# A change to a kernel

A Trainium2 kernel in raw Bass. Each change is traced through the code before it is run; then its result is given, and at the end why.

## The inputs

From the reference program:

~~~python
D_MODEL = 1024
BATCH = 1
SEQ = 1024
DEPTH = 1
DEC_BATCH = 8
DEC_SEQ = 4
PAST_LEN = 256
PAGE_SIZE = 128
HEAD_DIM = 64
W_FOX = D_MODEL // 4
W_NSA = D_MODEL // 4
W_HG = D_MODEL // 2
H_FOX = W_FOX // HEAD_DIM
H_NSA = W_NSA // HEAD_DIM
DK_HG = 128
DV_HG = 128
H_HG = W_HG // DV_HG
N_NSA_BRANCH_KV = 6
P_IN = 3 * W_FOX + H_FOX + W_NSA + N_NSA_BRANCH_KV * HEAD_DIM + 3 * H_NSA + 2 * H_HG * DK_HG + 2 * W_HG
Q_BLOCK = 128
FOX_FGATE_BIAS = 4.0
CMP_LEN = 32
CMP_STRIDE = 16
CMP_HIDDEN = 128
SLC_LEN = 64
SLC_TOPN = 16
N_LOCAL_FORCED = 2
WINDOW = 512
N_BUCKETS = 32
MAX_DIST = 128
HG_CHUNK = 64
N_EXPERTS = 16
N_GROUPS = 4
E_PER_GROUP = N_EXPERTS // N_GROUPS
TOPK = 2
D_EXPERT = 256
ALPHA = (2 * DEPTH) ** 0.25
BETA = (8 * DEPTH) ** -0.25
EPS = 1e-5
NEG = -1e30
BIG = 1e30
TINY = 1e-30
F32 = jnp.float32
kernel_name = 'hybrid_fox_nsa_hgrn2_grouped_moe_step'
~~~

The reference program's inputs, by name, type and shape:

~~~text
x_prompt: float32 [1, 1024, 1024]
x_sample: float32 [8, 4, 1024]
cache_fox_kv: float32 [1, 20, 128, 2, 4, 64]
cache_fox_logf: float32 [1, 20, 128, 4]
cache_nsa_kv: float32 [1, 20, 128, 4, 64]
state_nsa_win: float32 [1, 8, 256, 2, 64]
state_hgrn: float32 [1, 8, 4, 128, 128]
page_table: int32 [8, 2]
ln_in_g: float32 [1024]
ln_in_b: float32 [1024]
w_in: float32 [1, 1024, 3472]
b_in: float32 [1, 3472]
hg_lb_logits: float32 [1, 512]
hg_norm_g: float32 [1, 128]
nsa_cmp_w1: float32 [1, 2, 32, 64, 128]
nsa_cmp_w2: float32 [1, 2, 128, 64]
nsa_cmp_pe: float32 [1, 2, 32, 64]
rel_bias_table: float32 [32, 4]
w_out: float32 [1, 1024, 1024]
ln1_g: float32 [1, 1024]
ln1_b: float32 [1, 1024]
router_w: float32 [1024, 16]
router_bias: float32 [16]
exp_w1: float32 [1, 16, 1024, 256]
exp_w3: float32 [1, 16, 1024, 256]
exp_w2: float32 [1, 16, 256, 1024]
ln2_g: float32 [1, 1024]
ln2_b: float32 [1, 1024]
~~~

## The kernel

This version passes the check below. Parts that the changes do not touch are left out, as marked.

~~~python
import math
from contextlib import ExitStack
import numpy as np
import concourse.bass as bass
from concourse import mybir
F32 = mybir.dt.float32
I32 = mybir.dt.int32
ALU = mybir.AluOpType
ACT = mybir.ActivationFunctionType
AXX = mybir.AxisListType.X
P = 128
D = 1024
NC = D // P
SEQ = 1024
DB, DS = 8, 4
NS = DB * DS
NTOK = SEQ + NS
NT = 9
PAST, PAGE = 256, 128
NP = PAST // PAGE
H, HD = 4, 64
WIN, NCMP, NCMPS = 512, 63, 15
# ... lines 23 to 31 left out
GROUPS = (range(0, 3), range(3, 6), range(6, 9))
# ... lines 33 to 36 left out
SLCW, WINW = 1151, 767
STRIPW = SLCW + WINW
SK = PAST + NS
SKC = SK + NCMPS
def rows(t):
    return P if t < 8 else NS
# ... lines 43 to 45 left out
def shape_constants():
    parts, at = [], 0
    def put(name, a):
        nonlocal at
        full = np.zeros((P, a.shape[1]), np.float32)
# ... lines 51 to 55 left out
    put("ident", np.eye(P))
# ... lines 57 to 62 left out
    q_of, bk = i // 32, i % 32
# ... lines 64 to 85 left out
    put("tiles", np.tile(np.arange(TILES) * 1.0, (P, 1)))
# ... lines 87 to 90 left out
    for n, m_ in enumerate(LEVELS):
# ... lines 92 to 94 left out
    oh = np.zeros((33, STRIPW), np.float32)
    for w in range(SLCW):
        d = 1023 - w
        oh[bucket(d) if d >= 0 else 32, w] = 1
    for w in range(WINW):
        d = 639 - w
        oh[bucket(d) if 0 <= d < WIN else 32, SLCW + w] = 1
    return fl, lv.reshape(P, 8 * P), oh, np.full((1, H), MASKED, np.float32)
shape_constants()
CW = sum(w for _, w in CONST.values())
# ... lines 105 to 107 left out
        self.sems, self.count, self.at = {}, {}, {}
# ... lines 109 to 119 left out
class Engine:
# ... lines 121 to 124 left out
    def at(self, event):
        key, n = self.ev.known[event] if self.ev.known else ("counting", 1)
        return self.ev.sem(key), n
    def own(self):
        return self.ev.sem(self.last), self.ev.count[self.last]
    def done(self, *events):
        self.last = self.key
        return self.ev.add(self.key, 1, events)
    def moved(self, key, event=None):
        return self.ev.add(key, 16, [event or key])
    def free(self, ring):
        n, depth = self.jobs.get(ring, -1) + 1, len(self.banks[ring])
        return self.at(("drained", ring, n - depth) if n >= depth else "consts_in")
    def emptied(self, ring):
        return self.at(("drained", ring, self.jobs[ring]))
    def bank(self, ring):
        n = self.jobs[ring] = self.jobs.get(ring, -1) + 1
        return self.banks[ring][n % len(self.banks[ring])]
    def filled(self, ring, *events):
        return self.done(("filled", ring, self.jobs[ring]), *events)
    def full(self, ring):
        return self.at(("filled", ring, self.jobs.get(ring, -1) + 1))
    def job(self, ring):
        return self.bank(ring)
    def drained(self, ring, *events):
        return self.done(("drained", ring, self.jobs[ring]), *events)
# ... lines 151 to 153 left out
        return program(nc, ctx, t_in, t_out, known)
def program(nc, ctx, I, O_, known):
    ev = Events(nc, ctx, known)
    arena = ctx.enter_context(nc.sbuf_tensor("arena", [P, 53200], F32))
# ... lines 158 to 164 stand in the diff
        def take(self, n, *shape, dt=F32):
            a = arena[:, self.at:self.at + n]
            self.at += n
            assert self.at <= 53200, self.at
            if dt is not F32:
                a = a.bitcast(dt)
            if len(shape) == 1:
                a = a.rearrange("p (a b) -> p a b", a=shape[0])
            if len(shape) == 2:
                a = a.rearrange("p (a b c) -> p a b c", a=shape[0], b=shape[1])
            return a
    def skew(base, offset, *dims):
        return bass.AP(base.tensor, base.offset + offset, [list(base.ap[0])] + [list(d) for d in dims])
    z = Zone(0)
    consts = z.take(CW)
    C = {n: consts[:, a:a + w] for n, (a, w) in CONST.items()}
    ident, ones = C["ident"], C["ones"]
# ... lines 182 to 197 left out
    xT = z.take(NC * NTOK, NC)
    W = [z.take(4096, NC) for _ in range(2)]
    W_nkvg = Zone(z.at - 8192).take(NC * 400, NC)
    X1 = Zone(tail - NT * D).take(NT * D, NT)
    z = Zone(body)
    Q4 = z.take(4 * NTOK, 4)
    QT, oTs = Q4[:, :, 0:SEQ], Q4[:, :, SEQ:]
    zp = Zone(z.at)
    bcolq, b_fkv, b_nkvg = z.take(2 * H, 2), z.take(512), z.take(400)
    shared = z.at
    b_v, lvmask, reset, bcol, ebl = z.take(512), z.take(1024, 8, dt=I32), z.take(NTOK), z.take(20), z.take(16)
    hk, hb, ke = (z.take(NTOK) for _ in range(3))
# ... lines 210 to 217 stand in the diff
    V, AT, ATs, Sall, KeT = z.take(NT * P, NT), z.take(SEQ, 8), z.take(NS), z.take(9 * P, 9), z.take(9 * P, 9)
    S0, VM = z.take(DB * P, DB), z.take(DB * P, DB)
    assert z.at <= tail, (z.at, tail)
    z = Zone(shared)
# ... lines 222 to 228 left out
    strip_s, strip_w = [z.take(1024) for _ in range(2)], [z.take(640) for _ in range(2)]
    cumf, foxdiag = [z.take(1024) for _ in range(2)], [z.take(SEQ, 8) for _ in range(2)]
    S = [[z.take(1024) for _ in range(2)] for _ in range(2)]
    PT = [z.take(1024, 8) for _ in range(2)]
    Sw = [[zc.take(640), zc.take(64)] for _ in range(2)]
# ... lines 234 to 250 left out
    Ss = [zl.take(SK) for _ in range(4)]
    PTs = [z.take(3 * P, 3) for _ in range(4)]
# ... lines 253 to 262 left out
    rs, rb, rm, r1, r2, slot = (zr.take(NT * NE, NT) for _ in range(6))
# ... lines 264 to 269 left out
    hid, hT = [zx.take(FE) for _ in range(2)], [zx.take(2 * P, 2) for _ in range(2)]
    eb = [zx.take(FE) for _ in range(2)]
    xg = [zx.take(D, NC) for _ in range(2)]
    zy = Zone(body + 4 * NTOK + NT * D)
    xgT = [zy.take(D, NC) for _ in range(2)]
    ysb = [zy.take(D, 2) for _ in range(2)]
# ... lines 276 to 285 left out
    PAIRS = [(h, i, kinds) for h in range(H) for i in range(8) for kinds in (("fox", "slc"), ("win", "cmp"))]
    def unit_keys(kind, i):
        if kind == "cmp":
            return 0, min(8 * i + 7, NCMP), 1
        first = max(0, i - 4) if kind == "win" else 0
        return first * P, (i + 1 - first) * P, i + 1 - first
    def score_chunks(i, kinds):
        return [(j, a, min(512, unit_keys(kind, i)[1] - a)) for a in (0, 512) for j, kind in enumerate(kinds) if a < unit_keys(kind, i)[1]]
    def bias_pieces(h, i, kind, a, n):
        first, L, _ = unit_keys(kind, i)
        if kind == "fox":
# ... lines 297 to 299 left out
        if kind == "cmp":
            return [(0, n, skew(strip_s[h % 2], 896 - P * i + 31, [16, n]))]
        strip, off = (strip_s, 896 - P * i) if kind == "slc" else (strip_w, WIN - P * i)
        return [(0, n, strip[h % 2][:, off + first + a:off + first + a + n])]
    def least(i, kind, j):
        return 3 + 4 * j + sum(len(bias_pieces(0, i, kind, a, n)) for k, a, n in score_chunks(i, (kind,)))
# ... lines 306 to 314 left out
    x_rows = nc.dram_tensor("x_rows", (SLOTS, D), F32, kind="Internal").ap()
    y_rows = nc.dram_tensor("y_rows", (SLOTS, D), F32, kind="Internal").ap()
    block = ctx.enter_context(nc.Block())
    def bcast(src, n):
        return bass.AP(src.tensor, src.offset, [[0, P], [1, n]])
    def after(k, n):
        return not isinstance(k, int) or k >= n
    def load_rows(e, k, b):
        e.dma_start(xg[b], x_rows[bass.ds(k * P, P)].rearrange("p (c n) -> p c n", c=NC)).then_inc(msem[f"x{b}_loaded"], 16)
    def expert_of(e, k):
        at = bass.ds(k, 1)
        expert = e.value_load(ek_int[0:1, at], min_val=0, max_val=NE - 1)
        half = e.value_load(par_int[0:1, at], min_val=0, max_val=2)
        fresh = e.value_load(change_int[0:1, at], min_val=0, max_val=1)
        return expert, half, fresh
    def load_expert(e, b, expert, half, fresh):
        one = bass.ds(expert, 1)
        for dst, src in ((Wgu[:, bass.ds(half * NC, NC), 0:FE], I["exp_w1"]), (Wgu[:, bass.ds(half * NC, NC), FE:], I["exp_w3"]),
                         (Wd[:, bass.ds(half * 2, 2), :], I["exp_w2"])):
            e.dma_start(dst, src[0, one].rearrange("e (c p) f -> p (e c) f", p=P), cond=fresh).then_inc(msem[f"w{b}_loaded"], 16)
    @block.sync
    def _(e):
        E = Engine(ev, e, "sync")
        xp, xs = I["x_prompt"][0], I["x_sample"].rearrange("b t d -> (b t) d")
        for t in range(NT):
            e.dma_start(X1[:rows(t), t, :], xp[t * P:(t + 1) * P] if t < 8 else xs).then_inc(*E.moved(f"x{t}_in"))
            if t == 2:
                e.dma_start(ln_g, bcast(I["ln_in_g"], D)).then_inc(*E.moved("ln_in"))
                e.dma_start(ln_b, bcast(I["ln_in_b"], D)).then_inc(*E.moved("ln_in"))
                e.dma_start(consts, I["consts"]).then_inc(*E.moved("consts_in"))
                e.dma_start(tab33[0:32, :], I["rel_bias_table"]).then_inc(*E.moved("tab_in"))
                e.dma_start(tab33[32:33, :], I["masked_row"]).then_inc(*E.moved("tab_in"))
                e.dma_start(onehot[0:33, :], I["bucket_rows"]).then_inc(*E.moved("tab_in"))
        def load_w(k):
            if k >= 2:
                e.wait_ge(*E.at(("w_in used", k - 2)))
            dst = W_nkvg if k == 6 else W[k % 2]
            for a, c, n in w_blocks[k]:
                e.dma_start(dst[:, :, a:a + n], w_view[:, :, c:c + n]).then_inc(*E.moved(f"w{k % 2}_in", ("w_in", k)))
        load_w(0)
        b = I["b_in"][0]
        e.dma_start(b_v, bcast(b[HI:HI + 512], 512)).then_inc(*E.moved("hgrn_in"))
        e.dma_start(lvmask, I["level_masks"].rearrange("p (a b) -> p a b", a=8)).then_inc(*E.moved("hgrn_in"))
        e.dma_start(bcol[:, 0:8], b[HQ:HQ + 1024].rearrange("(h p) -> p h", p=P), allow_slow_non_contiguous=True).then_inc(*E.moved("hgrn_in"))
        e.dma_start(bcol[:, 8:12], b[HG:HG + 512].rearrange("(h p) -> p h", p=P), allow_slow_non_contiguous=True).then_inc(*E.moved("hgrn_in"))
        e.dma_start(bcol[:, 12:13], I["hg_norm_g"][0].rearrange("(p a) -> p a", a=1), allow_slow_non_contiguous=True).then_inc(*E.moved("hgrn_in"))
        e.dma_start(bcolq[0:64, 0, :], b[FQ:FQ + 256].rearrange("(h p) -> p h", p=HD), allow_slow_non_contiguous=True).then_inc(*E.moved("attn_in"))
        e.dma_start(bcolq[64:128, 0, :], b[NQ:NQ + 256].rearrange("(h p) -> p h", p=HD), allow_slow_non_contiguous=True).then_inc(*E.moved("attn_in"))
# ... lines 363 to 371 stand in the diff
        for h in range(H):
            if h:
                e.wait_ge(*E.at(("hgrn done", h - 1)))
            e.dma_start(S0, I["state_hgrn"][0, :, h].rearrange("b d v -> d b v")).then_inc(*E.moved("s0_in", ("s0", h)))
            load_w(2 + h)
        load_w(6)
        e.dma_start(w2[:, :, 0:64], I["nsa_cmp_w2"][0].rearrange("k x d -> x k d")).then_inc(*E.moved("cmp_in"))
# ... lines 379 to 390 stand in the diff
        e.dma_start(w1c[0:64], I["nsa_cmp_w1"][0, 0].rearrange("l d x -> d l x")).then_inc(*E.moved("cmp_in"))
        e.dma_start(w1c[64:128], I["nsa_cmp_w1"][0, 1].rearrange("l d x -> d l x")).then_inc(*E.moved("cmp_in"))
        e.wait_ge(*E.at(("w_in used", 6)))
        e.dma_start(pt_sb[0:1, :], I["page_table"].rearrange("b j -> (b j)").rearrange("(a n) -> a n", a=1)).then_inc(*E.moved("table_in"))
# ... lines 395 to 402 left out
        for n in range(DB * NP):
            page = page_of(n)
            bb, jj = n // NP, n % NP
            e.dma_start(Nc[:, bb, jj, :], nkp[bass.ds(page, 1)].rearrange("a p x -> p (a x)")).then_inc(*E.moved("cache_in"))
            e.dma_start(LFc[:, bb, jj, :], lfp[bass.ds(page, 1)].rearrange("a p x -> p (a x)")).then_inc(*E.moved("cache_in"))
        for bb in range(DB):
            e.dma_start(Wc[:, bb], I["state_nsa_win"][0, bb].rearrange("(j p) k d -> p j (k d)", p=P)).then_inc(*E.moved("cache_in"))
        for h in range(2, H):
            e.wait_ge(*E.at(("strips used", h - 2)))
            load_strips(h)
        e.wait_ge(*E.at("prompt attention done"))
        e.wait_ge(*E.at("kv_out"))
        for n in range(DB * NP):
            bb, jj = n // NP, n % NP
            e.dma_start(Fc[:, bb, jj, :], kvp[bass.ds(page_of(n), 1)].rearrange("a p x -> p (a x)")).then_inc(*E.moved(f"fox{bb // 2}_in"))
        e.wait_ge(*E.at("sample attention done"))
# ... lines 419 to 422 left out
        for t in range(NT):
            e.dma_start(X[:rows(t), t, :], x_spill[:rows(t), t * D:(t + 1) * D]).then_inc(*E.moved(f"xres{t}_in"))
        e.dma_start(ln_g, bcast(I["ln1_g"][0], D)).then_inc(*E.moved("ln1_in"))
        e.dma_start(ln_b, bcast(I["ln1_b"][0], D)).then_inc(*E.moved("ln1_in"))
        e.wait_ge(*E.at("projected out"))
        e.dma_start(rw, I["router_w"].rearrange("(c p) n -> p c n", p=P)).then_inc(*E.moved("router_in"))
        e.dma_start(rbias, bcast(I["router_bias"], NE)).then_inc(*E.moved("router_in"))
        e.wait_ge(*E.at("x1 normalised"))
        e.dma_start(ln_g, bcast(I["ln2_g"][0], D)).then_inc(*E.moved("ln2_in"))
        e.dma_start(ln_b, bcast(I["ln2_b"][0], D)).then_inc(*E.moved("ln2_in"))
# ... lines 433 to 435 left out
        e.wait_ge(*E.at("rows scattered"))
# ... lines 437 to 455 left out
        for t in range(NT):
            e.wait_ge(*E.at(("y normalised", t)))
            e.dma_start(yp[t * P:(t + 1) * P] if t < 8 else ys, X[:rows(t), t, :]).then_inc(*E.moved("y_out"))
        e.wait_ge(*E.at("y_out"))
    @block.tensor
    def _(e):
        E = Engine(ev, e, "tensor")
        E.banks = banks
# ... lines 464 to 491 stand in the diff
            e.wait_ge(*E.free("act"))
            bk = E.bank("act")
            for c in range(NC):
                last = mm(bk[:, 0:n], W[k % 2][:, c, m * P:(m + 1) * P], xT[:, c, a:a + n], start=c == 0, stop=c == NC - 1)
            last.then_inc(*E.filled("act", ("w_in used", k)))
        def project_values(h):
            for tiles in (range(0, 4), range(4, 8), range(8, 9)):
                e.wait_ge(*E.free("vec"))
                bk = E.bank("vec")
                for t in tiles:
                    r, o = rows(t), t % 4 * P
                    for c in range(NC):
                        last = mm(bk[:r, o:o + P], xT[:, c, t * P:t * P + r], W[h % 2][:, c, 3 * P:4 * P], start=c == 0, stop=c == NC - 1)
                last.then_inc(*E.filled("vec", ("w_in used", h)))
        def token_tile(t, w, width, k):
            r = rows(t)
            e.wait_ge(*E.free("vec"))
            bk = E.bank("vec")
            for c in range(NC):
                last = mm(bk[:r, 0:width], xT[:, c, t * P:t * P + r], w[:, c, 0:width], start=c == 0, stop=c == NC - 1)
            last.then_inc(*E.filled("vec", ("w_in used", k)))
        e.wait_ge(*E.at("xT by vec"))
        e.wait_ge(*E.at("xT by act"))
        for piece in pieces_of(0):
            project(*piece)
        for h in range(H):
# ... lines 518 to 539 left out
            for g in range(2):
                e.wait_ge(*E.free("act"))
                bk = E.bank("act")
                for c in range(4):
                    last = e.transpose(bk[:, c * P:(c + 1) * P], ke[:, (4 * g + c) * P:(4 * g + c + 1) * P], ident)
# ... lines 545 to 547 left out
            e.transpose(bk[:NS, 0:P], ke[:, SEQ:], ident).then_inc(*E.filled("act"))
# ... lines 549 to 589 left out
        def turn_keys(t):
# ... lines 591 to 593 left out
            for h in range(H):
                last = e.transpose(bk[0:64, h * P:(h + 1) * P], fkv[:, t, h * HD:(h + 1) * HD], ident)
            last.then_inc(*E.filled("act"))
        def turn_sparse_keys(t):
# ... lines 598 to 600 left out
            for j, a in enumerate((0, 64, 192)):
                last = e.transpose(bk[:, j * P:(j + 1) * P], nkvg[:, t, a:a + P], ident)
# ... lines 603 to 618 left out
        bk = E.bank("vec")
        e.transpose(bk[:, 0:32], pe_sb[0:32, :], ident[0:32, 0:32]).then_inc(*E.filled("vec"))
# ... lines 621 to 632 left out
        bk = E.bank("vec")
        mm(bk[:, 0:NCMP], w2d[:, 0:P], gx[:, 0:NCMP], start=True, stop=True).then_inc(*E.filled("vec"))
        e.wait_ge(*E.free("vec"))
        bk = E.bank("vec")
# ... lines 637 to 645 left out
        def scores(d):
            h, i, kinds = PAIRS[d]
            for j, a, n in score_chunks(i, kinds):
                kind = kinds[j]
# ... lines 650 to 654 left out
                mm(bk[:, 0:n], QT[s, h, i * P:(i + 1) * P], k[:, first + a:first + a + n], start=True, stop=True).then_inc(*E.filled("vec"))
        def transposes(d):
            h, i, kinds = PAIRS[d]
            e.wait_ge(*E.at(("probs", d)))
            for j, kind in enumerate(kinds):
                _, L, nb = unit_keys(kind, i)
# ... lines 661 to 667 left out
        def values(d):
# ... lines 669 to 672 left out
            if kinds[0] == "fox":
                e.wait_ge(*E.free("summed"))
# ... lines 675 to 679 left out
            else:
# ... lines 681 to 685 left out
                mm(bk[64:128, 0:P], VC[:n], pt[1][:n, 0, :], start=False, stop=True).then_inc(*E.filled("summed", ("values", d)))
        E.stage("attn")
        e.wait_ge(*E.at("KC ready"))
        e.wait_ge(*E.at("QT ready"))
        e.wait_ge(*E.at("KT by act"))
        e.wait_ge(*E.at("KT by vec"))
# ... lines 692 to 704 left out
        e.wait_ge(*E.at("prompt attention done"))
# ... lines 706 to 719 left out
        for b in range(DB):
            e.wait_ge(*E.at(f"fox{b // 2}_in"))
# ... lines 722 to 728 left out
        bk = E.bank("vec")
        for j, src in enumerate((fkv8[:NS, 0:P], fkv8[:NS, P:2 * P], nkvg8[:NS, 64:192], nkvg8[:NS, 256:384])):
# ... lines 731 to 735 left out
        bk = E.bank("vec")
# ... lines 737 to 743 left out
        bk = E.bank("vec")
        mm(bk[:, 0:SKC], TX, C["s_onehot"], start=True, stop=True).then_inc(*E.filled("vec"))
        e.wait_ge(*E.free("vec"))
        bk = E.bank("vec")
# ... lines 748 to 760 left out
        bk = E.bank("vec")
        mm(bk[:, 0:120], w2d[:, 0:P], gx[:, 0:120], start=True, stop=True).then_inc(*E.filled("vec"))
        e.wait_ge(*E.free("vec"))
        bk = E.bank("vec")
# ... lines 765 to 767 left out
        e.wait_ge(*E.at("sample keys by act"))
        e.wait_ge(*E.at("sample cmp ready"))
        e.wait_ge(*E.free("vec"))
        bk = E.bank("vec")
# ... lines 772 to 784 left out
        bk = E.bank("vec")
# ... lines 786 to 788 left out
        for k in range(4):
# ... lines 790 to 796 left out
            else:
                last = e.transpose(bk[:NCMPS, 0:P], Ss[k][:, 0:NCMPS], ident)
# ... lines 799 to 801 left out
        bk = E.bank("vec")
# ... lines 803 to 811 left out
        bk = E.bank("vec")
# ... lines 813 to 822 left out
        e.wait_ge(*E.at("sample attention done"))
        e.wait_ge(*E.at(("hgrn done", H - 1)))
        e.wait_ge(*E.at("wo_in"))
        def turn_x1(t):
            e.wait_ge(*E.at(("x1", t)))
            r = rows(t)
            for half in range(2):
                ring = "act" if half else "vec"
                e.wait_ge(*E.free(ring))
                bk = E.bank(ring)
                for c in range(4):
                    last = e.transpose(bk[:, c * P:c * P + r], X[:r, t, (4 * half + c) * P:(4 * half + c + 1) * P], ident[:r, :r])
                last.then_inc(*E.filled(ring, ("x1 read", t)))
        for t in range(NT):
            r = rows(t)
            for half in range(2):
                e.wait_ge(*E.free("vec"))
                bk = E.bank("vec")
                for c in range(NC):
                    src = oTh[:, c - 4, t * P:t * P + r] if c >= 4 else QT[:, c, t * P:t * P + r] if t < 8 else oTs[:, c, :]
                    last = mm(bk[:r], src, Wo[:, c, half * 512:(half + 1) * 512], start=c == 0, stop=c == NC - 1)
                last.then_inc(*E.filled("vec", "projected out"))
            if t in (5, 8):
                for x in GROUPS[t // 3 - 1]:
                    turn_x1(x)
        for t in GROUPS[-1]:
            turn_x1(t)
        e.wait_ge(*E.at("x1T by act"))
        e.wait_ge(*E.at("x1T by vec"))
        e.wait_ge(*E.at("router_in"))
        e.wait_ge(*E.free("vec"))
        bk = E.bank("vec")
        for t in range(NT):
            r = rows(t)
# ... lines 857 to 861 left out
        bk = E.bank("vec")
# ... lines 863 to 868 left out
        def turn_rows(k, b):
# ... lines 870 to 873 left out
            for half in range(2):
                for c in range(4):
                    last = e.transpose(xt_bank[half][:, c * P:(c + 1) * P], xg[b][:, 4 * half + c, :], ident)
                last.then_inc(msem["xt_filled"], 1)
        def turn_hidden(k, b):
            e.wait_ge(msem["hidden_done"], k + 2)
            e.wait_ge(msem["ht_done"], k + 1)
            e.transpose(ht_bank[:, 0:P], hid[b][:, 0:P], ident)
            e.transpose(ht_bank[:, P:2 * P], hid[b][:, P:2 * P], ident).then_inc(msem["ht_filled"], 1)
        def gate_up(k, b, w4):
            half = e.value_load(par_int[0:1, bass.ds(k, 1)], min_val=0, max_val=2)
# ... lines 885 to 889 left out
            for c in range(NC):
                w = Wgu[:, bass.ds(half * NC + c, 1), :].rearrange("p a n -> p (a n)")
                last = mm(gu_bank[b], xgT[b][:, c, :], w, start=c == 0, stop=c == NC - 1)
            last.then_inc(msem["gu_filled"], 1)
        def down(k, b):
            half = e.value_load(par_int[0:1, bass.ds(k, 1)], min_val=0, max_val=2)
            e.wait_ge(msem["ht_done"], k + 2)
            for o, done in enumerate(("y_by_act", "y_by_vec")):
                e.wait_ge(msem[done], k + 1)
                for f in range(2):
                    w = Wd[:, bass.ds(half * 2 + f, 1), o * 512:(o + 1) * 512].rearrange("p a n -> p (a n)")
# ... lines 901 to 922 left out
    def _(e):
        E = Engine(ev, e, "scalar")
        E.banks = banks
        act = e.activation
        def rsqrt_of_variance(tag, between=lambda g: None):
            E.stage(tag)
            for g, tiles in enumerate(GROUPS):
                r = rstd[:, tiles[0]:tiles[-1] + 1]
                e.wait_ge(*E.at(("variances", tag, g)))
                act(r, r, ACT.Ln).then_inc(*E.done())
                e.wait_ge(*E.own())
                act(r, r, ACT.Exp, scale=-0.5).then_inc(*E.done(("rstd", tag, g)))
                between(g)
        def transposed(dst, tag, tiles=range(NT)):
            for t in tiles:
                r = rows(t)
# ... lines 939 to 962 stand in the diff
        def projected(k, m, third):
            a, n = third
            e.wait_ge(*E.full("act"))
            bk = E.job("act")
            if k < H:
                dst = (HQs, HZ, HY)[m][k % 2]
                act(dst[:, a:a + n], bk[:, 0:n], ACT.Identity, bias=bcol[:, 4 * m + k:4 * m + k + 1]).then_inc(*E.drained("act", ("projected", k, m)))
                return
            w = min(n, SEQ - a)
            last = act(QT[:, m, a:a + w], bk[:, 0:w], ACT.Identity, bias=bcolq[:, 1, m:m + 1], scale=-HD ** -0.5)
            if w < n:
                last.then_inc(*E.done())
                last = act(QTs[:, m, :], bk[:, w:n], ACT.Identity, bias=bcolq[:, 0, m:m + 1], scale=HD ** -0.5)
            last.then_inc(*E.drained("act", "QT ready"))
        def softplus(h):
# ... lines 978 to 980 left out
            act(ke, ke, ACT.Exp, scale=-1.0).then_inc(*E.done())
            e.wait_ge(*E.own())
            act(ke, ke, ACT.Ln, bias=1.0).then_inc(*E.done(("softplus", h)))
        for n, piece in enumerate(pieces_of(0)):
# ... lines 985 to 992 stand in the diff
            oraw = hz
            if h:
                e.wait_ge(*E.at(("hgrn done", h - 1)))
            if h == H - 1:
                e.wait_ge(*E.at("bcolq ready"))
            e.wait_ge(*E.at(("projected", h, 2)))
            act(hs, hy, ACT.Exp, scale=-1.0).then_inc(*E.done(("gate exp", h)))
# ... lines 1000 to 1013 left out
            for g in range(2):
                e.wait_ge(*E.full("act"))
                bk = E.job("act")
                e.copy(KeT[:, 4 * g:4 * g + 4, :], bk.rearrange("p (c n) -> p c n", c=4)).then_inc(*E.drained("act"))
            e.wait_ge(*E.full("act"))
            bk = E.job("act")
            e.copy(KeT[:NS, 8, :], bk[:NS, 0:P]).then_inc(*E.drained("act", ("KeT", h)))
            if h < H - 1:
                softplus(h + 1)
            for a, n in CHUNKS:
                e.wait_ge(*E.full("act"))
                bk = E.job("act")
                e.copy(oraw[:, a:a + n], bk[:, 0:n]).then_inc(*E.drained("act"))
# ... lines 1027 to 1031 left out
            for a, n in THIRDS:
                e.wait_ge(*E.full("act"))
                bk = E.job("act")
                act(lev[1][:, a:a + n], bk[:, 0:n], ACT.Ln, scale=1.0 / P, bias=eps_col[:, 0:1]).then_inc(*E.drained("act"))
            e.wait_ge(*E.own())
            act(lev[1], lev[1], ACT.Exp, scale=-0.5).then_inc(*E.done(("rrms", h)))
# ... lines 1038 to 1040 left out
        for t in range(8):
            e.wait_ge(*E.full("act"))
            bk = E.job("act")
            e.copy(KT[0:64, :, t * P:(t + 1) * P], bk[0:64].rearrange("p (c n) -> p c n", c=4)).then_inc(*E.drained("act", "KT by act"))
        e.wait_ge(*E.at("gate logits"))
        act(LF, tmp9[:, :, 0:4], ACT.Abs).then_inc(*E.done())
        act(GT, tmp9[:, :, 4:16], ACT.Exp, scale=-1.0).then_inc(*E.done("gate exps"))
        e.wait_ge(*E.own())
        act(LF, LF, ACT.Exp, scale=-1.0).then_inc(*E.done())
        e.wait_ge(*E.own())
        act(LF, LF, ACT.Ln, bias=1.0).then_inc(*E.done("fox softplus"))
        E.stage("p3")
        def gelu_exp(n, tag):
            e.wait_ge(*E.at((tag, "inner")))
            act(gu[:, 0:n], gu[:, 0:n], ACT.Exp, scale=-1.5957691216057308).then_inc(*E.done((tag, "exp")))
        gelu_exp(126, "cmp hidden")
# ... lines 1057 to 1062 stand in the diff
                for j, kind in enumerate(kinds):
                    _, L, nb = unit_keys(kind, i)
                    w = min(P, L)
                    for a in range(0, nb, 4):
                        k = min(4, nb - a)
# ... lines 1068 to 1071 left out
                        e.copy(turned_tiles(d)[j][:w, a:a + k, :], bk[:w, 0:k * P].rearrange("p (c n) -> p c n", c=k)).then_inc(*E.drained("turned", ("pt", d, j)))
            if it < n:
                h, i, kinds = PAIRS[it]
                for j, kind in enumerate(kinds):
                    _, L, _ = unit_keys(kind, i)
# ... lines 1077 to 1088 stand in the diff
            bk = E.job("act")
            e.copy(FKT[:, :, b, :], bk.rearrange("p (c n) -> p c n", c=2)).then_inc(*E.drained("act", "sample keys by act"))
        gelu_exp(240, "sample cmp hidden")
        for k in range(4):
            e.wait_ge(*E.at(("sample scores", k)))
            s = Ss[k][:, 0:(SK if k < 3 else NCMPS)]
            act(s, s, ACT.Exp, bias=sm[:, k:k + 1], accum_out=ss[:, k:k + 1]).then_inc(*E.done(("sample exp", k)))
        rsqrt_of_variance("ln1", lambda g: transposed(x1T, "x1T by act", GROUPS[g - 1] if g else ()))
        transposed(x1T, "x1T by act", GROUPS[-1])
        e.wait_ge(*E.at("router logits"))
        act(rs, rs, ACT.Exp, scale=-1.0).then_inc(*E.done("router exp"))
        def rows_turned(k, b):
# ... lines 1101 to 1103 left out
            e.copy(xgT[b][:, 0:4, :], xt_bank[0].rearrange("p (c n) -> p c n", c=4)).then_inc(msem["xt_by_act"], 1)
        def gate_exp(k, b):
# ... lines 1106 to 1108 left out
            act(eb[b], gu_bank[b][:, 0:FE], ACT.Exp, scale=-1.0).then_inc(msem["exp_done"], 1)
        def hidden_turned(k, b):
            e.wait_ge(msem["ht_filled"], k + 1)
            e.copy(hT[b], ht_bank[:, 0:2 * P].rearrange("p (c n) -> p c n", c=2)).then_inc(msem["ht_done"], 1)
        def output(k, b):
# ... lines 1114 to 1116 left out
            e.copy(ysb[b][:, 0, :], dn_bank[0]).then_inc(msem["y_by_act"], 1)
# ... lines 1118 to 1136 left out
        rsqrt_of_variance("ln2")
    @block.vector
    def _(e):
        E = Engine(ev, e, "vector")
        E.banks = banks
        tt, ts, stt, cp = e.tensor_tensor, e.tensor_scalar, e.scalar_tensor_tensor, e.tensor_copy
        def layer_norm(Xt, tag, loaded, name, between=lambda g: None):
            e.memset(mv, 1.0).then_inc(*E.done())
            def last_steps(g):
                e.wait_ge(*E.own())
                e.wait_ge(*E.at(("rstd", tag, g)))
                for t in GROUPS[g]:
                    r = rows(t)
                    stt(Xt[:r, t, :], Xt[:r, t, :], rstd[:r, t:t + 1], ln_b[:r], ALU.mult, ALU.add).then_inc(*E.done((name, t)))
            for g, tiles in enumerate(GROUPS):
                for t in tiles:
                    r = rows(t)
                    loaded(t)
                    for half in range(2):
                        e.bn_stats(stats[:r, t, 6 * half:6 * half + 6], Xt[:r, t, 512 * half:512 * half + 512]).then_inc(*E.done())
                    if g and t == tiles[0]:
                        last_steps(g - 1)
                e.wait_ge(*E.own())
                for t in tiles:
                    r = rows(t)
                    e.bn_aggr(mv[:r, t, :], stats[:r, t, :]).then_inc(*E.done())
                e.wait_ge(*E.own())
                ts(rstd[:, tiles[0]:tiles[-1] + 1], mv[:, tiles[0]:tiles[-1] + 1, 1], EPS, None, ALU.add).then_inc(*E.done(("variances", tag, g)))
                if g == 0:
                    e.wait_ge(*E.at(f"{tag}_in" if tag != "ln0" else "ln_in"))
                for t in tiles:
                    r = rows(t)
                    stt(Xt[:r, t, :], Xt[:r, t, :], mv[:r, t, 0:1], ln_g[:r], ALU.subtract, ALU.mult).then_inc(*E.done())
                between(g)
            last_steps(len(GROUPS) - 1)
        def transposed(dst, tag, tiles=range(NT)):
            for t in tiles:
                r = rows(t)
                e.wait_ge(*E.full("vec"))
                bk = E.job("vec")
                cp(dst[:, 0:4, t * P:t * P + r], bk.rearrange("p (c n) -> p c n", c=4)[:, :, 0:r]).then_inc(*E.drained("vec", tag))
        E.stage("ln0")
        e.memset(eps_col, EPS).then_inc(*E.done(("eps", 0)))
        layer_norm(X1, "ln0", lambda t: e.wait_ge(*E.at(f"x{t}_in")), "x normal",
                   lambda g: transposed(xT, "xT by vec", GROUPS[g - 1] if g else ()))
        transposed(xT, "xT by vec", GROUPS[-1])
# ... lines 1183 to 1196 left out
        for h in range(H):
# ... lines 1198 to 1224 left out
            for l in range(10):
# ... lines 1226 to 1235 left out
                if l == 1:
                    b_h = b_v[:, h * P:(h + 1) * P].unsqueeze(1)
                    for g in range(2):
                        e.wait_ge(*E.full("vec"))
                        bk = E.job("vec")
                        tt(V[:, 4 * g:4 * g + 4, :], bk.rearrange("p (c n) -> p c n", c=4), b_h.to_broadcast([P, 4, P]), ALU.add).then_inc(*E.drained("vec"))
# ... lines 1242 to 1256 left out
            if h:
                e.wait_ge(*E.at(("states stored", h - 1)))
            vb = V[:NS, 8, :].unsqueeze(1).to_broadcast([NS, DB, P])
            tt(VM[:NS], vb, C["s_batch"][:NS].unsqueeze(2).to_broadcast([NS, DB, P]), ALU.mult).then_inc(*E.done(("VM", h)))
# ... lines 1261 to 1290 left out
        e.wait_ge(*E.at(("states stored", H - 1)))
        e.wait_ge(*E.at(("hgrn done", H - 1)))
        for t in range(NT):
# ... lines 1294 to 1296 left out
            dst = fkv[:, t, :] if t < 8 else fkv8[:NS]
            tt(dst, bk[:r], b_fkv[:r], ALU.add).then_inc(*E.drained("vec", ("fkv", t), "fkv ready"))
        e.memset(tmp9, 0.0).then_inc(*E.done())
        def sparse_keys_turned(t):
# ... lines 1301 to 1303 left out
            cp(KT[64:128, 0:2, t * P:(t + 1) * P], bk[64:128, P:3 * P].rearrange("p (c n) -> p c n", c=2)).then_inc(*E.drained("vec", "KT by vec"))
        for t in range(NT):
# ... lines 1306 to 1308 left out
            dst = nkvg[:, t, :] if t < 8 else nkvg8[:NS]
            tt(dst, bk[:r, 0:400], b_nkvg[:r], ALU.add).then_inc(*E.drained("vec", ("nkvg", t), "nkvg ready"))
# ... lines 1311 to 1315 left out
        bk = E.job("vec")
        cp(kcvc[:, SEQ:], bk[:, 0:32]).then_inc(*E.drained("vec", "kcvc ready"))
        e.wait_ge(*E.at("nkvg ready"))
        for src, dst in ((nkvg, tmp9[:, 0:8, :]), (nkvg8[:NS].rearrange("p (a n) -> p a n", a=1), tmp9[:NS, 8:9, :])):
            cp(dst[:, :, 0:4], src[:, :, 396:400]).then_inc(*E.done())
            cp(dst[:, :, 4:16], src[:, :, 384:396]).then_inc(*E.done("gate logits"))
# ... lines 1322 to 1355 left out
        bk = E.job("vec")
        cp(KC[64:128, 0:NCMP], bk[64:128, 0:NCMP]).then_inc(*E.drained("vec"))
        e.wait_ge(*E.full("vec"))
        bk = E.job("vec")
# ... lines 1360 to 1373 left out
        def scores(d):
# ... lines 1375 to 1380 left out
            if d % 16 == 0:
                e.wait_ge(*E.at(("strips", h)))
# ... lines 1383 to 1397 left out
        def normalise(d):
# ... lines 1399 to 1404 left out
            if d % 2 == 0:
                e.wait_ge(*E.own())
                L = (i + 1) * P
# ... lines 1408 to 1412 left out
        for it in range(n + 1):
# ... lines 1414 to 1429 left out
        bk = E.job("vec")
# ... lines 1431 to 1450 left out
        bk = E.job("vec")
        tt(f_bias, bk[:, 0:SK], C["s_mask"][:, 0:SK], ALU.add).then_inc(*E.drained("vec"))
        e.wait_ge(*E.full("vec"))
        bk = E.job("vec")
        tt(s_bias, bk[:, 0:SKC], C["s_mask"], ALU.add).then_inc(*E.drained("vec"))
        e.wait_ge(*E.full("vec"))
        bk = E.job("vec")
        tt(sg.rearrange("p (g h) -> p g h", g=3), bk[:, 0:12].rearrange("p (h g) -> p g h", g=3),
                            C["s_head"].unsqueeze(1).to_broadcast([P, 3, H]), ALU.mult).then_inc(*E.drained("vec"))
# ... lines 1460 to 1467 left out
        bk = E.job("vec")
        cp(KCs[64:128, :], bk[64:128, 0:120]).then_inc(*E.drained("vec"))
        e.wait_ge(*E.full("vec"))
        bk = E.job("vec")
# ... lines 1472 to 1502 left out
        for part in range(2):
            e.wait_ge(*E.full("vec"))
            bk = E.job("vec")
            for h in range(H):
                s = slice(64 * (h % 2), 64 * (h % 2) + 64)
                src = skew(bk[s, :], P * (h // 2) + 4 * h, [16, DB], [1, DS]) if part == 0 else skew(bk[0:64, :], 4 * h, [16, DB], [1, DS])
                dst = oTs[64 * part:64 * part + 64, h, :].rearrange("p (b q) -> p b q", q=DS)
                ins = cp(dst, src)
                ins.then_inc(*(E.done() if h < 3 else E.drained("vec", "sample attention done")))
        E.stage("p5")
        def add_residual(t):
            r = rows(t)
            e.wait_ge(*E.at(f"xres{t}_in"))
# ... lines 1516 to 1526 left out
        bk = E.job("vec")
# ... lines 1528 to 1540 left out
        for a in range(4):
            for b in range(a + 1, 4):
                dst = rg if first else rgm
# ... lines 1544 to 1576 left out
        bk = E.job("vec")
# ... lines 1578 to 1585 left out
        tt(slot, bk[:, 0:NT * NE].rearrange("p (t n) -> p t n", n=NE), cnt.unsqueeze(1).to_broadcast(b3), ALU.add).then_inc(*E.drained("vec"))
# ... lines 1587 to 1592 left out
        step(tt(rcmp, cum.unsqueeze(1).to_broadcast(tn), C["tiles"].unsqueeze(2).to_broadcast(tn), ALU.is_le))
# ... lines 1594 to 1598 left out
        step(ts(par[:, 0:NE], C["tiles"][:, 0:NE], 3.0, 3.0, ALU.mult, ALU.add))
# ... lines 1600 to 1652 left out
    def _(e):
        E = Engine(ev, e, "gpsimd")
        tt = e.tensor_tensor
        for t in range(NT):
            e.wait_ge(*E.at(("x normal", t)))
            e.dma_start(x_spill[:rows(t), t * D:(t + 1) * D], X1[:rows(t), t, :]).then_inc(*E.moved("x_spill"))
        E.stage("hgrn")
        for h in range(H):
# ... lines 1661 to 1672 left out
            e.dma_start(O_["new_hgrn_p"][0, 0, h], Sall[:, 8, :]).then_inc(*E.moved("hgrn_out", ("states stored", h)))
            e.wait_ge(*E.at(("new states", h)))
            e.dma_start(O_["new_hgrn_s"][0, :, h].rearrange("b d v -> d b v"), VM).then_inc(*E.moved("hgrn_out", ("states stored", h)))
# ... lines 1676 to 1693 left out
        e.dma_start(x_rows.rearrange("(k p) n -> p k n", p=P), ln_g.unsqueeze(1).to_broadcast([P, TILES, D])).then_inc(*E.moved("zeros stored"))
        for d, (h, i, kinds) in enumerate(PAIRS):
            if d % 16 == 0:
                if h == 0:
                    e.wait_ge(*E.at(("cumf", h)))
                    tt(foxdiag[h % 2], cumf[h % 2].rearrange("p (t k) -> p t k", t=8), C["diagmask"].unsqueeze(1).to_broadcast([P, 8, P]), ALU.add).then_inc(*E.done(("foxdiag", h)))
            if d % 16 == 9 and h + 1 < H:
                e.wait_ge(*E.at(("cumf", h + 1)))
                tt(foxdiag[(h + 1) % 2], cumf[(h + 1) % 2].rearrange("p (t k) -> p t k", t=8), C["diagmask"].unsqueeze(1).to_broadcast([P, 8, P]), ALU.add).then_inc(*E.done(("foxdiag", h + 1)))
# ... lines 1703 to 1708 left out
        e.wait_ge(*E.at("prompt attention done"))
        e.wait_ge(*E.at("kv_out"))
        e.wait_ge(*E.at(("states stored", H - 1)))
        e.wait_ge(*E.at("zeros stored"))
# ... lines 1713 to 1716 left out
        e.wait_ge(*E.at("zeros stored"))
        for t in range(NT):
            for n in range(2):
                e.indirect_dma_start(x_rows, bass.IndirectOffsetOnAxis(ap=s_int[:rows(t), n, t:t + 1], axis=0),
                                     X[:rows(t), t, :], None).then_inc(*E.moved("rows scattered"))
        e.wait_ge(*E.at("rows scattered"))
# ... lines 1723 to 1725 left out
        def store(k, b):
            e.wait_ge(msem["y_by_act"], k + 2)
            e.wait_ge(msem["y_by_vec"], k + 2)
            e.dma_start(y_rows[bass.ds(k * P, P)].rearrange("p (c n) -> p c n", c=2), ysb[b]).then_inc(msem[f"y{b}_stored"], 16)
# ... lines 1730 to 1734 left out
        for t in range(NT):
            if t >= 4:
                e.wait_ge(*E.at(("combined", t - 4)))
            for n in range(2):
                e.indirect_dma_start(gathered[:rows(t), 2 * (t % 4) + n, :], None, y_rows,
                                     bass.IndirectOffsetOnAxis(ap=s_int[:rows(t), n, t:t + 1], axis=0)).then_inc(*E.moved(f"gather{t % 4}", ("gathered", t)))
# ... lines 1741 to 1752 left out
    for _ in range(2):
# ... lines 1754 to 1759 left out
~~~

## The check

Each version is built for the chip and then run in the instruction-level simulator with its race detector on. The run must end, and the outputs must be finite and agree with the reference within bounds. A version can fail by a data race, a semaphore race, a deadlock, NaN or inf, wrong values, a read of memory that it has not written, or a refusal by the build. The simulator fills memory that was never written with NaN and refuses most reads of bytes that still belong to an earlier tile.

## Change 1, to the kernel above

~~~diff
--- before.py
+++ after.py
@@ -158,7 +158,7 @@
     banks = {r: [ctx.enter_context(nc.psum_tensor(f"{r}{n}", [P, 512], F32))[:, :] for n in range(4)] for r in ("vec", "act")}
     banks["turned"], banks["summed"] = banks["act"][0:3], banks["act"][3:4]
     x_spill = nc.dram_tensor("x_spill", (P, NT * D), F32, kind="Internal").ap()
-    strip_rows = nc.dram_tensor("strip_rows", (H, P, STRIPW), F32, kind="Internal").ap()
+    strip_rows = nc.dram_tensor("strip_rows", (H, STRIPW), F32, kind="Internal").ap()
     class Zone:
         def __init__(self, at):
             self.at = at
@@ -210,8 +210,7 @@
     zs = Zone(z.at)
     hs, qe = (z.take(NTOK) for _ in range(2))
     HQs, HZ, HY = ([Q4[:, n, :], z.take(NTOK)] for n in range(3))
-    tab33, tabB, onehot = zs.take(H), zs.take(H * P, H), zs.take(STRIPW)
-    strip_tmp = [zs.take(STRIPW) for _ in range(2)]
+    tab33, onehot, strip_tmp = zs.take(H), zs.take(STRIPW), zs.take(STRIPW)
     assert max(z.at, zs.at) <= tail - NT * D
     z = Zone(tail - NT * D)
     lev = [z.take(NTOK) for _ in range(2)]
@@ -363,9 +362,8 @@
         e.dma_start(b_fkv, bcast(b[FK:FK + 512], 512)).then_inc(*E.moved("attn_in"))
         e.dma_start(b_nkvg[:, 0:396], bcast(b[NKV:NKV + 396], 396)).then_inc(*E.moved("attn_in"))
         e.dma_start(b_nkvg[:, 396:400], bcast(b[FF:FF + 4], 4)).then_inc(*E.moved("attn_in"))
-        for h in range(H):
-            e.wait_ge(*E.at(("strip rows", h)))
-            e.dma_start(strip_rows[h], strip_tmp[h % 2]).then_inc(*E.moved(f"strip{h % 2}_out", ("strip stored", h)))
+        e.wait_ge(*E.at("strip rows"))
+        e.dma_start(strip_rows, strip_tmp[0:H, :]).then_inc(*E.moved("strips_out", "strips stored"))
         load_w(1)
         e.wait_ge(*E.at("x transposed pe"))
         e.wait_ge(*E.at("x_spill"))
@@ -379,12 +377,11 @@
         e.dma_start(pe_sb[0:32, :].rearrange("l (k d) -> l k d", k=2), I["nsa_cmp_pe"][0].rearrange("k l d -> l k d")).then_inc(*E.moved("cmp_in"))
         e.wait_ge(*E.at(("hgrn done", H - 1)))
         e.wait_ge(*E.at(("states stored", H - 1)))
-        for h in range(2, H):
-            e.wait_ge(*E.at(("strip stored", h)))
+        e.wait_ge(*E.at("strips stored"))
         def load_strips(h):
-            at = strip_rows.offset + h * P * STRIPW
-            e.dma_start(strip_s[h % 2], bass.AP(strip_rows.tensor, at + 127, [[STRIPW - 1, P], [1, 1024]])).then_inc(*E.moved(f"strip{h % 2}_in", ("strips", h)))
-            e.dma_start(strip_w[h % 2], bass.AP(strip_rows.tensor, at + SLCW + 127, [[STRIPW - 1, P], [1, 640]])).then_inc(*E.moved(f"strip{h % 2}_in", ("strips", h)))
+            for dst, n, at in ((strip_s, 1024, 0), (strip_w, 640, SLCW)):
+                src = bass.AP(strip_rows.tensor, strip_rows.offset + h * STRIPW + at + 127, [[-1, P], [1, n]])
+                e.dma_start(dst[h % 2], src).then_inc(*E.moved(f"strip{h % 2}_in", ("strips", h)))
         load_strips(0)
         load_strips(1)
         e.wait_ge(*E.at(("w_in used", 5)))
@@ -464,28 +461,22 @@
         mm = e.matmul
         E.stage("p1")
         e.wait_ge(*E.at("consts_in"))
-        def bias_rows(h):
-            for a in range(0, STRIPW, 512):
-                n = min(512, STRIPW - a)
-                e.wait_ge(*E.free("act"))
-                bk = E.bank("act")
-                mm(bk[:, 0:n], tabB[:33, h, :], onehot[:33, a:a + n], start=True, stop=True).then_inc(*E.filled("act"))
         e.wait_ge(*E.at("tab_in"))
-        e.wait_ge(*E.at("tabB"))
-        bias_rows(0)
-        for g, tiles in enumerate(GROUPS):
-            for t in tiles:
-                e.wait_ge(*E.at(("x normal", t)))
-                r = rows(t)
-                for half in range(2):
-                    ring = "act" if half else "vec"
-                    e.wait_ge(*E.free(ring))
-                    bk = E.bank(ring)
-                    for c in range(4):
-                        last = e.transpose(bk[:, c * P:c * P + r], X1[:r, t, (4 * half + c) * P:(4 * half + c + 1) * P], ident[:r, :r])
-                    last.then_inc(*E.filled(ring, "x transposed pe"))
-            for h in ((1,), (2, 3), ())[g]:
-                bias_rows(h)
+        for a in range(0, STRIPW, 512):
+            n = min(512, STRIPW - a)
+            e.wait_ge(*E.free("act"))
+            bk = E.bank("act")
+            mm(bk[0:H, 0:n], tab33[:33, :], onehot[:33, a:a + n], start=True, stop=True).then_inc(*E.filled("act"))
+        for t in range(NT):
+            e.wait_ge(*E.at(("x normal", t)))
+            r = rows(t)
+            for half in range(2):
+                ring = "act" if half else "vec"
+                e.wait_ge(*E.free(ring))
+                bk = E.bank(ring)
+                for c in range(4):
+                    last = e.transpose(bk[:, c * P:c * P + r], X1[:r, t, (4 * half + c) * P:(4 * half + c + 1) * P], ident[:r, :r])
+                last.then_inc(*E.filled(ring, "x transposed pe"))
         def project(k, m, third):
             a, n = third
             e.wait_ge(*E.at(("w_in", k)))
@@ -939,24 +930,13 @@
                 e.wait_ge(*E.full("act"))
                 bk = E.job("act")
                 e.copy(dst[:, 4:8, t * P:t * P + r], bk.rearrange("p (c n) -> p c n", c=4)[:, :, 0:r]).then_inc(*E.drained("act", tag))
-        def strip_rows_out(h):
-            if h >= 2:
-                e.wait_ge(*E.at(("strip stored", h - 2)))
-            for a in range(0, STRIPW, 512):
-                n = min(512, STRIPW - a)
-                e.wait_ge(*E.full("act"))
-                bk = E.job("act")
-                act(strip_tmp[h % 2][:, a:a + n], bk[:, 0:n], ACT.Identity, scale=-1.0).then_inc(*E.drained("act", ("strip rows", h)))
-        def between_groups(g):
-            for h in ((), (1,), (2, 3))[g]:
-                if h != 3:
-                    transposed(xT, "xT by act", GROUPS[g - 1])
-                strip_rows_out(h)
         E.stage("ln0")
-        e.wait_ge(*E.at("tab_in"))
-        e.copy(tabB[:33], tab33[:33].unsqueeze(2).to_broadcast([33, H, P])).then_inc(*E.done("tabB"))
-        strip_rows_out(0)
-        rsqrt_of_variance("ln0", between_groups)
+        for a in range(0, STRIPW, 512):
+            n = min(512, STRIPW - a)
+            e.wait_ge(*E.full("act"))
+            bk = E.job("act")
+            act(strip_tmp[0:H, a:a + n], bk[0:H, 0:n], ACT.Identity, scale=-1.0).then_inc(*E.drained("act", "strip rows"))
+        rsqrt_of_variance("ln0", lambda g: transposed(xT, "xT by act", GROUPS[g - 1] if g else ()))
         transposed(xT, "xT by act", GROUPS[-1])
         e.wait_ge(*E.at("hgrn_in"))
         E.stage("hgrn")
@@ -985,8 +965,7 @@
             projected(*piece)
             if n == 2:
                 softplus(0)
-        for h in range(2, H):
-            e.wait_ge(*E.at(("strip stored", h)))
+        e.wait_ge(*E.at("strips stored"))
         for h in range(H):
             in_levels, in_outputs, in_sums = pieces_during(h)
             hz, hy = HZ[h % 2], HY[h % 2]
@@ -1057,6 +1036,12 @@
         E.stage("attn")
         n = len(PAIRS)
         for it in range(n + 4):
+            d = it - 4
+            if d >= 0 and d % 2:
+                h, i, _ = PAIRS[d]
+                e.wait_ge(*E.full("summed"))
+                bk = E.job("summed")
+                e.copy(QT[:, h, i * P:(i + 1) * P], bk[:, 0:P]).then_inc(*E.drained("summed", "prompt attention done"))
             d = it - 2
             if 0 <= d < n:
                 h, i, kinds = PAIRS[d]
@@ -1077,12 +1062,6 @@
                     e.wait_ge(*E.at(("scores", it, j)))
                     s, sm_ = score_tiles(it)[j][:, 0:L], small[:, it % 4]
                     act(s, s, ACT.Exp, scale=-1.0, bias=sm_[:, least(i, kind, j):least(i, kind, j) + 1], accum_out=sm_[:, j:j + 1]).then_inc(*E.done(("exps", it)))
-            d = it - 4
-            if d >= 0 and d % 2:
-                h, i, _ = PAIRS[d]
-                e.wait_ge(*E.full("summed"))
-                bk = E.job("summed")
-                e.copy(QT[:, h, i * P:(i + 1) * P], bk[:, 0:P]).then_inc(*E.drained("summed", "prompt attention done"))
         E.stage("p4")
         for b in range(DB):
             e.wait_ge(*E.full("act"))
~~~

### Trace

1. Hunks in order.
 - `strip_rows` shrinks from (H, P, STRIPW) to (H, STRIPW) in DRAM.
 - In the `zs` zone `tabB` goes and `strip_tmp` becomes one buffer.
 - Sync: four strip stores become one, event "strips stored", semaphore `strips_out`.
 - `load_strips` reads with a partition step of -1.
 - Tensor: `bias_rows` becomes four matmuls with 4 output partitions; the transposes become one plain loop.
 - Scalar: `strip_rows_out`, `between_groups` and the `tabB` copy go; four drains precede the norm.
 - Scalar: one wait on "strips stored" before the heads.
 - Scalar attention loop: the `summed` copy moves from the end of a trip to its start.

2. Do the new matmuls compute the old rows? Formerly `tabB[:33, h, :]` held column h of the table repeated 128 times, so all 128 output rows were equal. Now lhsT is `tab33[:33, :]`, [33, 4], and rhs is `onehot[:33, a:a + n]`, so the output is [4, n] with row h the bias of head h. STRIPW = 1151 + 767 = 1918; chunks are 512, 512, 512, 382, each inside one 2 KiB bank. The ACT scale of -1.0 is kept. Writers are the three DMAs on "tab_in", and tensor waits for "tab_in". Operands start at partition 0 and stay in legal memories.

3. Are addresses in `load_strips` equal? Old: `at + 127 + p*(STRIPW-1) + j`, which is row p, column 127 - p + j. New: `h*STRIPW + at + 127 - p + j`. For p = 0, j = 1023 the column is 1150, the last of SLCW; for p = 127, j = 0 it is 0. For the window part the last column is 1151 + 127 + 639 = 1917, the end of the row, and the least is 1151. For h = 3 the last element is 3*1918 + 1917 = 7671 of 7672. In bounds, same values.

4. Is a step of -1 over the partition dim acceptable in a DRAM source? The innermost dim is `[1, n]`, contiguous, so each partition row is one run. Overlapping rows are a source, and the Trainium skill's DMA page says a source may repeat elements; the destination names each byte once. The skill does not say whether a DRAM-side outer step may be negative. No printed line rejects it, so this remains a residual build or simulator risk.

5. Is the DRAM write ordered before the reads? Sync waits "strip rows", whose last increment is the fourth drain. The four ACT writes are on a strict FIFO engine and each increments on completion. The store carries `moved("strips_out", "strips stored")`; sync then waits `E.at("strips stored")` before defining and calling `load_strips`. The key `strips_out` receives exactly one 16, so no other increment can satisfy the wait.

6. Ring `act` at the start. Jobs 0..3 are strips, with `free` resolving to "consts_in". The transpose of tile t uses job 4 + t and waits for drain t. Scalar drains 0..3 first, then rstd 0, rstd 1, group 0, rstd 2, group 1, group 2. Tensor's group 0 needs "x normal" 0..2, which vector issues after rstd 0. Act job 7 (tile 3) needs drain 3, a strip; job 8 (tile 4) needs drain 4, tile 0, drained after rstd 1. Vector gives "variances" 1 before its own group 0 drain, and group 1's normalisation follows that drain only in trip g = 2. Vec job 4 (tile 4) needs tile 0 drained by vector in `between(1)`. No cycle. Total act jobs fall from 16 to 4, a drop of 12, a multiple of 4, so later bank phases are unchanged.

7. Zone aliasing. New: `tab33` 0..4, `onehot` 4..1922, `strip_tmp` 1922..3840. The overlay is `hs` 0..1056, `qe` 1056..2112, then second buffers of HQs, HZ, HY up to 5280. Formerly `strip_tmp` began at 4 + 512 + 1918 = 2434, clear of `qe`; now it covers `qe` columns 866..1055 on partitions 0..3. Could `qe` be written while the store still reads? Scalar waits "strips stored" before the head loop, so ("gate exp", 0) and the second-buffer projections come after it. The first projections land in `Q4`, outside the zone. The writes of `qe` are in omitted lines, so their chain to scalar's wait is not visible; `hs` itself is written by scalar after the wait.

8. Removed waits: "tabB", scalar's "tab_in", and the strip-stored reuse waits. Scalar no longer reads `tab33`; there is a single strip buffer with no reuse. Overwriting `onehot` follows the matmuls because their fills precede scalar's drains.

9. Moved `summed` copy: can scalar now wait for values(it-4) while tensor is stuck on scalar? The tensor loop is omitted, so the plausible dependency is tested. At odd it, d = it-4 is win/cmp. values(d) needs "pt" of d, copied in scalar trip d+2, already past. Should transposes(it-2) come first on tensor, that pair is also win/cmp: at most 5 blocks give 2 jobs, plus 1 for cmp, so 3 jobs for 3 `turned` banks, with all earlier jobs drained by trip it-1. Its "probs" need exps(it-2), also past. Tensor is therefore not held by scalar's trip `it` there. The 4-job case (fox/slc, i = 4 to 7) occurs at even it, when no `summed` wait exists.

10. First trips: it = 5 copies d = 1, whose `pt` was made at it = 3. Last: it = 67 copies d = 63. Vector's normalise(it) needs exps(it), later in the same trip, but values(it-4) does not depend on it.

11. Does the earlier copy overwrite `QT` still being read? `QT[:, h, i block]` is read by the scores of pairs d-1 and d; values(d) follow those on tensor, and the copy waits for that fill. The last "prompt attention done" is still the final drain at it = 67. Banks act[0:3] and act[3:4] are disjoint, so no collision is added.

12. Weighing: arithmetic, bounds, ring order and semaphore counts close on printed lines. The riskiest new access is the reversed DRAM read in `load_strips`; its data order is closed by `e.wait_ge(*E.at("strips stored"))` and its range by step 3. The new overlap of `strip_tmp` with `qe` is the second risk, guarded by scalar's wait before the heads. The forecast is a pass.

Verdict before the run: it passes the check (chance of passing: 77 in 100).

### Result

The version was refused by the build.

~~~text
ValueError: I-125: neuron-cc cannot compile the DMA traced at kernel.py:384. Its source access pattern on strip_rows is [[-1, 128], [1, 1024]] ([step, count] in elements, after Bass reshaped it to match the other side), starting at element 127. Dim 0 has a step of -1, and only a later dim may step backwards through DRAM. Issue one DMA for each step of dim 0, or copy in forward order and reorder afterwards (a matmul with a flipped identity reverses the partitions of finite values).
  line 1737, in kernel: r = run_bass_kernel_spmd(nc, [{f"in_{n}": a for n, a in arrays.items()}], core_ids=[0])
~~~

## Trying a fix

Step 4 named the negative DRAM step but left it as a residual risk; the build refuses it. The named pattern is the `strip_s` load of head 0: `[[-1, 128], [1, 1024]]`, starting at 0 + 0 + 127. The `strip_w` load from the same line has the same step and would start at 1278. Shrinking `strip_rows` to one row per head set this off: column 127 - p + j falls as partition p rises, so dim 0 must step by -1. One repair is a forward partition step to the same value. With 128 equal rows in DRAM, a step of `STRIPW - 1` = 1917 moves one row down and one column back. One broadcast store can make those rows, keeping the four small matmuls, single buffer and single event.

~~~diff
--- before.py
+++ after.py
@@ -159,5 +159,5 @@
     banks["turned"], banks["summed"] = banks["act"][0:3], banks["act"][3:4]
     x_spill = nc.dram_tensor("x_spill", (P, NT * D), F32, kind="Internal").ap()
-    strip_rows = nc.dram_tensor("strip_rows", (H, STRIPW), F32, kind="Internal").ap()
+    strip_rows = nc.dram_tensor("strip_rows", (H, P, STRIPW), F32, kind="Internal").ap()
     class Zone:
         def __init__(self, at):
@@ -364,5 +364,5 @@
         e.dma_start(b_nkvg[:, 396:400], bcast(b[FF:FF + 4], 4)).then_inc(*E.moved("attn_in"))
         e.wait_ge(*E.at("strip rows"))
-        e.dma_start(strip_rows, strip_tmp[0:H, :]).then_inc(*E.moved("strips_out", "strips stored"))
+        e.dma_start(strip_rows, strip_tmp[0:H, :].unsqueeze(1).to_broadcast([H, P, STRIPW])).then_inc(*E.moved("strips_out", "strips stored"))
         load_w(1)
         e.wait_ge(*E.at("x transposed pe"))
@@ -381,5 +381,5 @@
         def load_strips(h):
             for dst, n, at in ((strip_s, 1024, 0), (strip_w, 640, SLCW)):
-                src = bass.AP(strip_rows.tensor, strip_rows.offset + h * STRIPW + at + 127, [[-1, P], [1, n]])
+                src = bass.AP(strip_rows.tensor, strip_rows.offset + h * P * STRIPW + at + 127, [[STRIPW - 1, P], [1, n]])
                 e.dma_start(dst[h % 2], src).then_inc(*E.moved(f"strip{h % 2}_in", ("strips", h)))
         load_strips(0)
~~~

Both loads now step forward by 1917, and the largest window column is still 1917, inside row 0 of its head. The store repeats only its source, as the printed `ln_g` broadcast does, and names each destination element once. It is still one increment of 16, so the waits hold. The remaining risks are the `qe` overlap, whose order rests on left-out lines, and the moved `summed` copy, which the refused build never tried. Chance of passing: 82 in 100.

The patched version passed the check.

The run confirms that forward steps of `STRIPW - 1` are accepted and that the outputs agree; it was not run on a chip. The patch cures the fault and adds no wait. It gives up the compact DRAM tensor: `strip_rows` holds 128 copies of each row again. The four matmuls, single buffer and single store stay. The `qe` overlap and the moved `summed` copy passed with the rest, but neither was tested alone.

## Why change 1 failed

The rule comes from the build's message: a DRAM access may not step backwards in dim 0, only in a later dim. Values, bounds and order do not enter into it. Before the change the partition dim of `strip_rows` protected `load_strips`: every partition had its own copy of the row, so the skew could be read with a forward step.

On a chip. The build refuses this version, so no program exists and nothing reaches a chip.

The trace in hindsight. Step 4 stopped short. It met the deciding operand and ended "No printed line rejects it, so this remains a residual build or simulator risk". Step 12 went wrong: it called this access the riskiest, but answered it with a wait for the data order and with bounds, neither of which bears on whether the pattern is legal, and forecast a pass. It also called the `qe` overlap guarded by scalar's wait, although step 7 had found that the link from the writes of `qe` to that wait rests on left-out lines.

The diff itself gave the cue: the removed lines kept a copy of the row per partition and read it with `STRIPW - 1`, and the change put `-1` in dim 0. That was the only backward step that the diff added, and it deserved the greatest weight under a refusal by the build.

Step 3's arithmetic is right. In step 6 the 16 and 4 count only the strip jobs of ring `act`, not its total; the drop of 12 holds. Step 7 found that `strip_tmp` now covers `qe` columns 866 to 1055. The patched version does not touch that layout, nor the matmuls or the moved `summed` copy, so its pass supports the trace there without testing each alone.

To carry over. When the access pattern of a DMA's source or destination in DRAM changes, check the sign of the step in dim 0, as the pattern stands after Bass reshapes it to match the other side, separately from bounds and values: by the build's message a backward step is allowed only in a later dim.
